# A change to a kernel

A Trainium2 kernel in Tile for eight cores. Each change is traced through the code before it is run; then its result is given, and at the end why.

## The inputs

From the reference program:

~~~python
D_MODEL = 2048
BATCH = 1
SEQ = 256
DEPTH = 1
PLE_DIM = 256
SC_WIDTH = D_MODEL // 2
SC_KERNEL = 3
CF_WIDTH = D_MODEL // 2
CF_KERNEL = 31
GLA_HEADS = 4
GLA_KEY_DIM = D_MODEL // 2
GLA_VAL_DIM = D_MODEL
GLA_DK = GLA_KEY_DIM // GLA_HEADS
GLA_DV = GLA_VAL_DIM // GLA_HEADS
GLA_GATE_RANK = 16
GLA_GATE_NORMALIZER = 16.0
GLA_CHUNK = 64
D_FF = -(-8 * D_MODEL // (3 * 256)) * 256
EPS = 1e-6
IN_SPLITS = (SC_WIDTH, SC_WIDTH, SC_WIDTH,
             CF_WIDTH, CF_WIDTH,
             GLA_KEY_DIM, GLA_KEY_DIM, GLA_VAL_DIM,
             GLA_VAL_DIM, GLA_GATE_RANK,
             D_MODEL, D_MODEL, D_MODEL)
IN_COLS = sum(IN_SPLITS)
kernel_name = "hybrid_conv_conformer_gla_trunk"
_drawn_inputs = setup_float32
def setup_float32(seed: int = 0) -> dict:
    key = jax.random.key(0)
    ks = jax.random.split(key, 24)
    nrm = lambda k, shape, scale: jax.random.normal(k, shape, jnp.float32) * scale
    gain = lambda k, shape: 1.0 + 0.05 * jax.random.normal(k, shape, jnp.float32)
    L = DEPTH
    return {
        "x": nrm(ks[0], (BATCH, SEQ, D_MODEL), 1.0),
        "p": nrm(ks[1], (DEPTH, BATCH, SEQ, PLE_DIM), 1.0),
        "g_mix": gain(ks[2], (L, D_MODEL)),
        "w_in": nrm(ks[3], (L, D_MODEL, IN_COLS), D_MODEL ** -0.5),
        "sc_conv_w": nrm(ks[4], (L, SC_KERNEL, SC_WIDTH), SC_KERNEL ** -0.5),
        "sc_conv_b": nrm(ks[5], (L, SC_WIDTH), 0.01),
        "w_sc_out": nrm(ks[6], (L, SC_WIDTH, D_MODEL), SC_WIDTH ** -0.5),
        "cf_conv_w": nrm(ks[7], (L, CF_KERNEL, CF_WIDTH), CF_KERNEL ** -0.5),
        "cf_conv_b": nrm(ks[8], (L, CF_WIDTH), 0.01),
        "cf_ln_g": gain(ks[9], (L, CF_WIDTH)),
        "cf_ln_b": nrm(ks[10], (L, CF_WIDTH), 0.01),
        "w_cf_out": nrm(ks[11], (L, CF_WIDTH, D_MODEL), CF_WIDTH ** -0.5),
        "w_gla_gk": nrm(ks[12], (L, GLA_GATE_RANK, GLA_KEY_DIM), GLA_GATE_RANK ** -0.5),
        "b_gla_gk": nrm(ks[13], (L, GLA_KEY_DIM), 0.01),
        "g_gla_norm": gain(ks[14], (L, GLA_DV)),
        "w_gla_out": nrm(ks[15], (L, GLA_VAL_DIM, D_MODEL), GLA_VAL_DIM ** -0.5),
        "w_o": nrm(ks[16], (L, D_MODEL, D_MODEL), D_MODEL ** -0.5),
        "g_ffn": gain(ks[17], (L, D_MODEL)),
        "w_gate_up": nrm(ks[18], (L, D_MODEL, 2 * D_FF), D_MODEL ** -0.5),
        "w_down": nrm(ks[19], (L, D_FF, D_MODEL), D_FF ** -0.5),
        "g_ple": gain(ks[20], (L, D_MODEL)),
        "w_ple_gate": nrm(ks[21], (L, D_MODEL, D_MODEL), D_MODEL ** -0.5),
        "w_ple": nrm(ks[22], (L, PLE_DIM, D_MODEL), PLE_DIM ** -0.5),
        "g_final": gain(ks[23], (D_MODEL,)),
    }
def setup_float32(seed=0):
    import zlib
    import numpy as np
    out = dict(_drawn_inputs(seed))
    spreads = {}
    factors = {'sc_conv_b': 21.535,
     'cf_conv_b': 8.0,
     'cf_ln_g': 3.468,
     'cf_ln_b': 33.236,
     'b_gla_gk': 8.0,
     'g_gla_norm': 4.379,
     'g_ple': 30.682,
     'g_ffn': 3.052}
    for name, (base, spread) in spreads.items():
        noise = np.random.default_rng([zlib.crc32(name.encode()), seed]).standard_normal(out[name].shape)
        drawn = base * np.exp(spread * noise) if base else spread * noise
        out[name] = __import__('jax').numpy.asarray(drawn.astype(out[name].dtype))
    for name, factor in factors.items():
        out[name] = (out[name] * factor).astype(out[name].dtype)
    return out
def setup_inputs():
    return {k: jnp.asarray(v).astype(jnp.bfloat16) for k, v in setup_float32(0).items()}
~~~

## The kernel

This version passes the check below. Parts that the changes do not touch are left out, as marked.

~~~python
import numpy as np
import concourse.bass as bass
from concourse import mybir
G8 = [list(range(8))]
BF = mybir.dt.bfloat16
F32 = mybir.dt.float32
ACT = mybir.ActivationFunctionType
ALU = mybir.AluOpType
AX = mybir.AxisListType
CORES = ("core_a", "core_b", "hbm")
PAIRS = ("core_a", "core_b")
D = 2048
T = 256
P = 128
KT = D // P
EPS = 1e-6
O_SCB, O_SCC, O_SCX, O_CFA, O_CFG = 0, 1024, 2048, 3072, 4096
# ... lines 18 to 23 stand in the diff
        "g_ffn": (None, CORES),
        "g_ple": (None, CORES),
        "g_final": (CORES,),
        "sc_conv_w": (None, None, CORES),
        "sc_conv_b": (None, CORES),
        "cf_conv_w": (None, None, CORES),
# ... lines 30 to 45 left out
def kernel(tc, ins, outs):
    nc = tc.nc
    out = outs[0]
    V, S, PE, GP = nc.vector, nc.scalar, nc.tensor, nc.gpsimd
    pid = nc.partition_id()
# ... lines 51 to 53 left out
    with ExitStack() as st:
        cst = st.enter_context(tc.sbuf_pool(name="cst", bufs=1))
        wp = st.enter_context(tc.sbuf_pool(name="wp", bufs=1))
        ap_ = st.enter_context(tc.sbuf_pool(name="act", bufs=1))
        ps = st.enter_context(tc.psum_pool(name="ps", bufs=4))
        pt = st.enter_context(tc.psum_pool(name="pt", bufs=2))
        est = ExitStack()
        ep = est.enter_context(tc.sbuf_pool(name="early", bufs=1))
        tpool = [est.enter_context(tc.sbuf_pool(name="tmpe", bufs=8))]
        nbuf = [4, 2]
        class _TP:
            def tile(self, shape, dt, name, bufs=None):
                n_ = int(np.prod(shape[1:])) * (4 if dt == F32 else 2)
                if bufs == 1:
                    return ep.tile(shape, dt, name=name)
                tag, nb = ("f16", 8) if n_ <= 16 else ("f512", nbuf[0]) if n_ <= 512 else ("f1k", nbuf[1])
                return tpool[0].tile(shape, dt, name=name, tag=tag, bufs=nb)
        tp = _TP()
        def win_slice(off, width, k0=0, k1=KT):
            return w_in[0, k0 * P:k1 * P, bass.ds(off, width)].rearrange("(k p) c -> p k c", p=P)
        def wload(dst, src):
            nc.sync.dma_start(out=dst, in_=src)
# ... lines 76 to 86 stand in the diff
        nc.scalar.dma_start(out=rows1[:], in_=ins["g_mix"][0, :].rearrange("(a b) -> a b", b=P))
        for h in range(2):
            for q_ in range(2):
                nc.sync.dma_start(out=x_sb[:, h, q_ * 1024:(q_ + 1) * 1024],
# ... lines 91 to 107 stand in the diff
        R_ = {}
        n = 0
        for nm, ap in (("cf_w", ins["cf_conv_w"][0]), ("sc_w", ins["sc_conv_w"][0]), ("sc_b", ins["sc_conv_b"][:, :]),
                       ("cf_b", ins["cf_conv_b"][:, :]),
                       ("ln_g", ins["cf_ln_g"][:, :]), ("ln_b", ins["cf_ln_b"][:, :]),
                       ("gn", ins["g_gla_norm"][0, :].rearrange("(a b) -> a b", b=P)),
                       ("g_ffn", ins["g_ffn"][0, :].rearrange("(a b) -> a b", b=P)),
                       ("g_ple", ins["g_ple"][0, :].rearrange("(a b) -> a b", b=P))):
            m = ap.shape[0]
            R_[nm] = n
            (nc.scalar if nm == "g_ple" else nc.gpsimd).dma_start(out=rows[n:n + m, :], in_=ap)
            n += m
        NR = n
# ... lines 121 to 126 left out
        wlr = cst.tile([P, KT, 16], BF, name="wlr")
        wqk, wv = part(bg0, 0, KT, 256), part(bg0, 8192, KT, 256)
        wcg, wca, wscc, wscx, wscb = [part(bg1, 2048 * i, KT, 128) for i in range(5)]
        wgo, wma, wmb = part(bg2, 0, KT, 256), part(bg2, 4096, KT, 256), part(bg2, 8192, KT, 256)
        wmc, woc, wgla = part(bg3, 0, KT, 256), part(bg3, 4096, KT, 256), part(bg3, 8192, KT, 256)
        wm = [wma, wmb, wmc]
        wload(wlr[:], win_slice(O_LR, 16))
        def load_win(dst, off):
            for k0 in (0, 8):
                wload(dst[:, k0:k0 + 8, :], win_slice(off, dst.shape[2], k0, k0 + 8))
        load_win(wqk, (pid % 2) * 1024 + head * 256 + O_Q)
        load_win(wv, pid * 256 + O_V)
# ... lines 139 to 145 stand in the diff
            for k0 in (0, 8):
                wload(t[:, k0:k0 + 8, :], src[0, k0 * P:(k0 + 8) * P, :].rearrange("(k p) c -> p k c", p=P))
        def gate(dst, src):
            V.tensor_copy(dst, src)
        bg4 = big("bg4")
        wo, wpg = part(bg4, 0, KT, 256), part(bg4, 4096, KT, 256)
# ... lines 152 to 161 stand in the diff
                cc.wait_inc(cc.sems[0], inc, acquire=[dst])
        ms_ctx = tc.manual_schedule(engines=ORDER)
        ms_ctx.__enter__()
        wps = pt.tile([P, P], F32, name="wps", tag="s0", bufs=1)
        for _ in range(56):
            PE.matmul(wps[:], lhsT=onesb[:], rhs=onesb[:], start=True, stop=True)
        gmix = cst.tile([P, KT], F32, name="gmix")
        hT = ep.tile([P, KT, T], BF, name="hT")
        ss = cst.tile([P, 2, 4], F32, name="ss")
        r0 = cst.tile([P, 2], F32, name="r0")
        dgr = ep.tile([P, 2, P], BF, name="dgr")
        CK = 31
# ... lines 174 to 194 stand in the diff
            tr = ps.tile([P, 4, P], F32, name="tr", tag="m")
            for j in range(4):
                PE.matmul(tr[:, j, :], lhsT=x_sb[:, h, (k0 + j) * P:(k0 + j + 1) * P], rhs=dgr[:, h, :],
                          start=True, stop=True)
            return tr
        def trv(h, k0, tr):
            if k0 % 8 == 0 or (h == 1 and k0 == 12):
                V.tensor_tensor(hT[:, k0:k0 + 4, h * P:(h + 1) * P], tr[:],
                                gmix[:, k0:k0 + 4].unsqueeze(2).to_broadcast([P, 4, P]), ALU.mult)
            else:
                for j in range(4):
                    S.activation(hT[:, k0 + j, h * P:(h + 1) * P], tr[:, j, :], ACT.Copy,
                                 scale=gmix[:, k0 + j:k0 + j + 1])
        sq(0, 0)
        sq(0, 1)
        V.tensor_copy(gmix[:], gm_ps[:])
        rsum(0)
        sq(1, 0)
# ... lines 213 to 228 stand in the diff
        def colmm2(w):
            z = ps.tile([P, 2, T], F32, name="zp", tag="m")
            for t_ in range(2):
                colmm(z[:, t_, :], w, t_ * P)
            return z
        lrT = cst.tile([17, T], BF, name="lrT")
        V.memset(lrT[:], 1.0)
        lp = ps.tile([16, T], F32, name="lp", tag="m")
        qkp = ps.tile([P, T], F32, name="qkp", tag="m")
        for a, b in HV:
            for k in range(KT):
                PE.matmul(lp[:, a:b], lhsT=wlr[:, k, :], rhs=hT[:, k, a:b], start=(k == 0), stop=(k == KT - 1))
            for k in range(KT):
                PE.matmul(qkp[:, a:b], lhsT=wqk[:, k, 0:P], rhs=hT[:, k, a:b], start=(k == 0), stop=(k == KT - 1))
        S.copy(lrT[0:16, :], lp[:])
        qkq = ps.tile([P, T], F32, name="qkq", tag="m")
        gp = pt.tile([P, 2, T], F32, name="gp", tag="t")
        for k in range(KT):
            PE.matmul(qkq[:], lhsT=wqk[:, k, P:2 * P], rhs=hT[:, k, :], start=(k == 0), stop=(k == KT - 1))
# ... lines 248 to 252 left out
        S.copy(qkm[:, T:2 * T], qkq[:])
        rq = xe[:, 4096:8192].rearrange("p (r f) -> p r f", r=8)
        allgather(rq, qkm[:], "R p f -> S p R f", "qk")
        kz = ep.tile([P, 2, T], BF, name="kz")
        gate(wscc[0:1, 0, 0:1], qkm[0:1, T:T + 1])
        load_win(wscc, pid * 128 + O_SCC)
        load_win(wscx, pid * 128 + O_SCX)
        load_win(wscb, pid * 128 + O_SCB)
        load_win(wgo, pid * 256 + O_G)
        load_win(wma, pid * 256 + O_MA)
        F2 = [P, 2, T]
        ab = ep.tile(F2, F32, name="ab")
# ... lines 265 to 272 stand in the diff
        bcum = ep.tile(F2, F32, name="bcum")
        for t_ in range(2):
            V.tensor_tensor_scan(bcum[:, t_, :], mn[:, t_, :], zer[:], 0.0, ALU.add, ALU.add)
        b4 = bcum[:].rearrange("p t (b s) -> p (t b) s", s=SB)
        ctr = b4[:, :, SB // 2 - 1:SB // 2]
        dd = ep.tile([P, 2 * NBK, SB], F32, name="dd")
        V.tensor_tensor(dd[:], b4, ctr.to_broadcast([P, 2 * NBK, SB]), ALU.subtract)
# ... lines 280 to 298 stand in the diff
            for k in range(KT):
                PE.matmul(vp[:, h, :], lhsT=hT[:, k, h * P:(h + 1) * P], rhs=wv[:, k, :], start=(k == 0), stop=(k == KT - 1))
        S.copy(vb[:], vp[:])
        cgp = ps.tile([P, T], F32, name="cgp", tag="m")
        colmm(cgp[:], wcg, 0)
        csig = zer
        S.activation(csig[:], cgp[:], ACT.Tanh, scale=0.5)
        u_pad = ep.tile([P, CK - 1 + T], BF, name="u_pad")
        V.memset(u_pad[:, 0:CK - 1], 0.0)
        en = ep.tile([P, 2, NBK, SB], BF, name="en")
        S.activation(en[:].rearrange("p t b s -> p (t b s)"), dd[:].rearrange("p b s -> p (b s)"), ACT.Exp, scale=-1.0 / 16)
        eq = ep.tile(F2, BF, name="eq")
# ... lines 311 to 328 left out
        P0 = ep.tile([P, T], BF, name="P0")
        P1 = ep.tile([P, P], BF, name="P1")
        s0 = pt.tile([P, T], F32, name="s0", tag="s0", bufs=1)
        s1 = pt.tile([P, P], F32, name="s1", tag="s1", bufs=1)
        for B in range(NBK):
            for t_ in range(2):
                PE.matmul(s0[:, B * SB:(B + 1) * SB], lhsT=Kp[:, t_, B * T:B * T + P],
                          rhs=Qp[:, t_, B * SB:(B + 1) * SB], start=(t_ == 0), stop=(t_ == 1))
        HB = NBK // 2
        for B in range(HB, NBK):
# ... lines 339 to 346 stand in the diff
        S.copy(scc[:], sccp[:])
        oT = mn
        st6 = cst.tile([P, 6], F32, name="st6")
        sqo = ep.tile(F2, BF, name="sqo")
        op_ = ps.tile(F2, F32, name="op_", tag="m")
        for e in range(2):
            PE.matmul(op_[:, e, :], lhsT=vb[:, 0, e * P:(e + 1) * P], rhs=P0[:], start=True, stop=False)
            PE.matmul(op_[:, e, P:T], lhsT=vb[:, 1, e * P:(e + 1) * P], rhs=P1[:], start=False, stop=True)
        V.tensor_copy(oT[:], op_[:])
        S.activation(sqo[:].rearrange("p e t -> p (e t)"), op_[:].rearrange("p e t -> p (e t)"), ACT.Square)
        cv = ps.tile([P, T], F32, name="cv", tag="m")
        for j in range(CK):
            PE.matmul(cv[:], lhsT=dgw[:, j, :], rhs=u_pad[:, j:j + T], start=(j == 0), stop=(j == CK - 1))
        sp = pt.tile([P, 6], F32, name="sp", tag="t")
# ... lines 361 to 366 left out
        S.activation(cb[:, 1, :], cv[:], ACT.Square, bias=vc("cf_b"))
        V.tensor_scalar(cacc[:], cv[:], vc("cf_b"), None, ALU.add)
        scxp = ps.tile([P, T], F32, name="scxp", tag="m")
        for k in range(KT):
            PE.matmul(scxp[:], lhsT=wscx[:, k, :], rhs=hT[:, k, :], start=(k == 0), stop=(k == KT - 1))
            if k == 7:
                for h in range(2):
                    for q_ in range(2):
                        PE.matmul(sp[:, q_ * 2 + h:q_ * 2 + h + 1], lhsT=cb[:, q_, h * P:(h + 1) * P], rhs=onesb[:, 0:1], start=True, stop=True)
                V.tensor_copy(st6[:], sp[:])
        stg = ap_.tile([P, 8, 6], F32, name="stg")
        allgather(stg[:], st6[:], "R p f -> S p R f", "st")
# ... lines 379 to 384 stand in the diff
        V.memset(s_pad[:, 0:2], 0.0)
        V.tensor_tensor(s_pad[:, 2:], scc[:], scxp[:], ALU.mult)
        sacc = tp.tile([P, T], F32, name="sacc", bufs=1)
        V.tensor_scalar(sacc[:], s_pad[:, 0:T], vc("sc_w", 0), vc("sc_b"), ALU.mult, ALU.add)
        for j in range(1, 3):
            V.scalar_tensor_tensor(sacc[:], s_pad[:, j:j + T], vc("sc_w", j), sacc[:], ALU.mult, ALU.add)
        bps = ps.tile([P, T], F32, name="bps", tag="m")
        colmm(bps[:], wscb, 0)
        msg1 = [ap_.tile([P, 4, P], BF, name=f"msg1_{h}") for h in range(2)]
        for h, (a, b) in enumerate(HV):
            V.tensor_tensor(msg1[h][:, 0, :], sacc[:, a:b], bps[:, a:b], ALU.mult)
        gz = colmm2(wgo)
        cs4 = cst.tile([P, 4], F32, name="cs4")
        V.tensor_reduce(cs4[:], stg[:, :, 0:4].rearrange("p r f -> p f r"), AX.X, ALU.add)
        mr = cst.tile([P, 6], F32, name="mr")
        mu = mr[:, 0:2]
        V.tensor_scalar(mu, cs4[:, 0:2], 1.0 / 1024, None, ALU.mult)
        mu2 = cst.tile([P, 2], F32, name="mu2")
        V.tensor_tensor(mu2[:], mu, mu, ALU.mult)
        var = cst.tile([P, 4], F32, name="var")
        V.scalar_tensor_tensor(var[:, 0:2], cs4[:, 2:4], 1.0 / 1024, mu2[:], ALU.mult, ALU.subtract)
# ... lines 406 to 412 stand in the diff
        dg = dd[:].rearrange("p b s -> p (b s)").bitcast(BF).rearrange("p (n c) -> p n c", c=P)
        for i0, i1 in ((0, 4), (6, 8), (4, 6)):
            V.tensor_tensor(dg[:, i0:i1], identb[:].unsqueeze(1).to_broadcast([P, i1 - i0, P]),
                            hl[:, i0:i1].unsqueeze(2).to_broadcast([P, i1 - i0, P]), ALU.mult)
        th = ab
        S.activation(th[:].rearrange("p e t -> p (e t)"), gz[:].rearrange("p e t -> p (e t)"), ACT.Tanh, scale=0.5)
        V.tensor_scalar(th[:], th[:], 0.5, 0.5, ALU.mult, ALU.add)
        for e in range(2):
            V.scalar_tensor_tensor(th[:, e, :], gz[:, e, :], vc("gn", e), th[:, e, :], ALU.mult, ALU.mult)
        V.tensor_tensor(oT[:], oT[:], th[:], ALU.mult)
        sm = ap_.tile([P, 3, 2, T], BF, name="sm")
# ... lines 424 to 449 left out
        for h in range(2):
            if h == 0:
                ev = xe[:, 0:4096].rearrange("p (r s t) -> p r s t", r=8, s=4)
            else:
                ev = xe[:, 4096:8192].rearrange("p (r s t) -> p r s t", r=8, s=4)
            allgather(ev.rearrange("p r s t -> p r (s t)"), msg1[h][:].rearrange("p s t -> p (s t)"),
                      "R p f -> S p R f", f"a{h}")
            y1.append(ev)
        gate(wgla[0:1, 0, 0:1], msg1[1][0:1, 1, 0:1])
        load_k16(wgla, ins["w_gla_out"])
        load_k16(wo, ins["w_o"])
        w_gu = ins["w_gate_up"]
        bgg, bgu = big("bgg"), big("bgu")
        wgu = [part(bgg, 0, KT, 704), part(bgu, 0, KT, 704)]
        pid704 = pid * 704
        FC = 384
        def load_gu(j, i, kh):
            c0, c1 = ((0, FC), (FC, 704))[j]
# ... lines 468 to 483 stand in the diff
            for c in range(2):
                for k in range(KT):
                    PE.matmul(mz[:, c, :], lhsT=wmc[:, k, c * P:(c + 1) * P], rhs=hT[:, k, a:b], start=(k == 0), stop=(k == KT - 1))
            mt = tp.tile([P, 2, P], BF, name="mth")
# ... lines 488 to 499 stand in the diff
            msg2 = ap_.tile([P, 2, P], BF, name=f"msg2_{h}")
            ups = [ps.tile([P, 3, P], F32, name="up", tag="m") for c in range(2)]
            for c in range(2):
                cs = slice(c * P, (c + 1) * P)
                for i in range(2):
                    for r in range(8):
                        PE.matmul(ups[c][:, i, :], lhsT=woc[:, i * 8 + r, cs], rhs=ev[:, r, i, :], start=(r == 0), stop=(r == 7))
            for c in range(2):
                cs = slice(c * P, (c + 1) * P)
                for r in range(8):
                    for e in range(2):
                        PE.matmul(ups[c][:, 2, :], lhsT=wgla[:, r * 2 + e, cs], rhs=ev[:, r, 2 + e, :],
                                  start=(r == 0 and e == 0), stop=(r == 7 and e == 1))
            ts = []
            for c in range(2):
# ... lines 515 to 519 left out
                ts.append(t1)
            for c in range(2):
                t3 = tp.tile([P, P], F32, name="t3")
                V.tensor_tensor(t3[:], ups[c][:, 2, :], sm[:, 2, c, a:b], ALU.mult)
                V.tensor_tensor(msg2[:, c, :], ts[c][:], t3[:], ALU.add)
            ev2 = gbuf[:, h, 0:2048].rearrange("p (r f) -> p r f", r=8)
            allgather(ev2, msg2[:].rearrange("p s t -> p (s t)"), "R p f -> S p R f", f"b{h}")
            g2.append(ev2)
            if h == 0:
                gate(wgu[0][0:1, 8, 0:1], msg2[0:1, 1, 0:1])
                load_gu(0, 0, 1)
                mhalf_gate(1)
        est.close()
        lp_ = st.enter_context(tc.sbuf_pool(name="late", bufs=1, reuse_waits="tile"))
        nbuf[:] = [8, 3]
        tpool[0] = st.enter_context(tc.sbuf_pool(name="tmpl", bufs=8, reuse_waits="tile"))
        x1 = lp_.tile([P, 2, T], F32, name="x1")
# ... lines 537 to 569 stand in the diff
            for c in range(2):
                xp_ = ps.tile([P, P], F32, name="xp_", tag="m")
                for k in range(KT):
                    PE.matmul(xp_[:], lhsT=wo[:, k, c * P:(c + 1) * P], rhs=g2[h][:, k // 2, (k % 2) * P:(k % 2 + 1) * P],
# ... lines 574 to 604 stand in the diff
        msg4s = [[lp_.tile([P, 3, P], BF, name=f"msg4_{h}{j}") for j in range(2)] for h in range(2)]
        ev4s = [xe[:, 0:6144], lp_.tile([P, 6144], BF, name="ev4_1")[:]]
        for h in range(2):
            V.memset(msg4s[h][1][64:128, 2, :], 0.0)
        def ffn_half(h, j):
            msg4, R1 = msg4s[h][j], R1s[h]
            ev4 = ev4s[h][:, j * 3072:(j + 1) * 3072].rearrange("p (r s t) -> p r s t", r=8, s=3)
            def evac(i, gsrc, usrc, np_):
                g_ = tp.tile([P, P], F32, name="g_")
                V.tensor_tensor(g_[:np_, :], gsrc, R1[:np_, :], ALU.mult)
                s_ = tp.tile([P, P], F32, name="s_")
                S.activation(s_[:np_, :], g_[:np_, :], ACT.Silu)
                u_ = tp.tile([P, P], F32, name="u_")
                if np_ == P:
                    V.tensor_tensor(u_[:], usrc, R1[:], ALU.mult)
                else:
                    S.copy(u_[0:64, :], usrc)
                    V.tensor_tensor(u_[0:64, :], u_[0:64, :], R1[0:64, :], ALU.mult)
                V.tensor_tensor(msg4[:np_, i, :], s_[:np_, :], u_[:np_, :], ALU.mult)
            if j == 0:
# ... lines 625 to 632 stand in the diff
                    evac(i, FG[:, i, :], FU[:], P)
                    if h == 1 and i == 0:
                        S.copy(wrem[:, :, 0:64], wgu[0][:, :, 640:704])
                        V.tensor_copy(wrem[:, :, 64:128], wgu[1][:, :, 640:704])
            else:
                for i in (0, 2, 1):
                    FG = ps.tile([P, P], F32, name="FG1", tag="m")
# ... lines 640 to 647 left out
            allgather(ev4.rearrange("p r s t -> p r (s t)"), msg4[:].rearrange("p s t -> p (s t)"),
                      "R p f -> S p R f", f"d{h}{j}")
            g4[h].append(ev4)
        g4 = [[], []]
        bgd = big("bgd")
        wdn = part(bgd, 0, 48, 256)
        wdv = ins["w_down"][0].rearrange("(r f) c -> f r c", f=704)
        def load_dn(b_):
            n_ = 128 if b_ < 5 else 64
            wload(wdn[0:n_, b_ * 8:b_ * 8 + 8, :], wdv[b_ * P:b_ * P + n_, :, :])
        ffn_half(0, 0)
# ... lines 659 to 665 stand in the diff
            load_dn(b_)
        ffn_half(0, 1)
        gate(wpg[0:1, 0, 0:1], msg4s[0][1][0:1, 1, 0:1])
        load_k16(wpg, ins["w_ple_gate"])
        ffn_half(1, 1)
        x2 = lp_.tile([P, 2, T], F32, name="x2")
        x2s = [lp_.tile([P, 256], F32, name=f"x2s_{h}") for h in range(2)]
# ... lines 673 to 682 stand in the diff
            dps = [ps.tile([P, P], F32, name="dp_", tag="m") for c in range(2)]
            for j in range(2):
                for c in range(2):
                    cs = slice(c * P, (c + 1) * P)
                    for i in range(3):
                        for r in range(8):
                            if j == 1 and i == 2:
                                PE.matmul(dps[c][:], lhsT=wdn[0:64, 40 + r, cs], rhs=g4[h][1][0:64, r, 2, :], start=False, stop=(r == 7))
                            else:
# ... lines 692 to 746 stand in the diff
~~~

## The check

Each version is built for the chip and then run in the instruction-level simulator with its race detector on. The run must end, and the outputs must be finite and agree with the reference within bounds. A version can fail by a data race, a semaphore race, a deadlock, NaN or inf, wrong values, a read of memory that it has not written, or a refusal by the build. The simulator fills memory that was never written with NaN and refuses most reads of bytes that still belong to an earlier tile. Tile gives a tile its slot at its first write; tiles of one tag take their slots in the order in which the code first writes them, while other ready work may be reordered; a deadlock over slots is found when the kernel is built.

## Change 1, to the kernel above

~~~diff
--- before.py
+++ after.py
@@ -18,6 +18,7 @@
 O_Q, O_K, O_V, O_G, O_LR = 5120, 6144, 7168, 9216, 11264
 O_MA, O_MB, O_MC = 11280, 13328, 15376
 SUB = 32
+RD = float(D) ** -0.5
 NB = T // SUB
 def input_shard_spec():
     return {
@@ -76,11 +77,13 @@
         ident_np = np.eye(P, dtype=np.float32)
         tri_np = np.triu(np.ones((P, P), np.float32))
         itab = nc.inline_tensor(ident_np.astype(mybir.dt.np(BF)), name="itab")
-        ctab = nc.inline_tensor(np.concatenate([ident_np, tri_np, np.ones((P, P), np.float32)], axis=1), name="ctab")
+        ctab = nc.inline_tensor(np.concatenate([tri_np, np.ones((P, P), np.float32)], axis=1).astype(mybir.dt.np(BF)), name="ctab")
         identb = cst.tile([P, P], BF, name="identb")
         rows1 = cst.tile([KT, P], BF, name="rows1")
         wgk = cst.tile([17, 256], BF, name="wgk")
-        cf32 = cst.tile([P, 3 * P], F32, name="cf32")
+        mask0 = cst.tile([P, 2 * P], BF, name="mask0")
+        ident32 = cst.tile([P, P], F32, name="ident32")
+        ones32 = cst.tile([P, P], F32, name="ones32")
         xe = ap_.tile([P, 4 * D], BF, name="xe")
         x_sb = xe[:, 0:2 * D].rearrange("p (h d) -> p h d", h=2)
         nc.scalar.dma_start(out=identb[:], in_=itab[:])
@@ -91,17 +94,14 @@
                                   in_=ins["x"][0, h * P:(h + 1) * P, q_ * 1024:(q_ + 1) * 1024])
         nc.scalar.dma_start(out=wgk[0:16, :], in_=ins["w_gla_gk"][0])
         nc.scalar.dma_start(out=wgk[16:17, :], in_=ins["b_gla_gk"][:, :])
-        ident32 = cf32[:, 0:P]
-        tri32 = cf32[:, P:2 * P]
-        mask0 = cf32[:, P:3 * P]
-        ones32 = cf32[:, 2 * P:3 * P]
+        V.memset(ones32[:], 1.0)
         onesb = cst.tile([P, P], BF, name="onesb")
         V.memset(onesb[:], 1.0)
-        mhalf = cst.tile([P, 4], F32, name="mhalf")
-        V.memset(mhalf[:], -0.5)
         NBK = 4
         SB = T // NBK
         KW = NBK * T
+        mhalf = cst.tile([P, 4], F32, name="mhalf")
+        V.memset(mhalf[:], -0.5)
         Kp = ep.tile([P, 2, KW + T], BF, name="Kp")
         V.memset(Kp[:], 0.0)
         rows = cst.tile([64, P], BF, name="rows")
@@ -139,7 +139,7 @@
         load_win(wcg, pid * 128 + O_CFG)
         load_win(wca, pid * 128 + O_CFA)
         x_own = ep.tile([P, 2, 256], BF, name="x_own")
-        p_sb = ep.tile([P, 2, 256], BF, name="p_sb")
+        p_sb = cst.tile([P, 2, 256], BF, name="p_sb")
         gfin = cst.tile([P, 256], BF, name="gfin")
         w_ple = cst.tile([P, 2, 256], BF, name="w_ple")
         def load_k16(t, src):
@@ -152,10 +152,8 @@
         HV = [(0, P), (P, T)]
         def vc(nm, i=0):
             return vec[:, R_[nm] + i:R_[nm] + i + 1]
-        def rsqrt(dst, ss, n_, scale):
-            t = tp.tile([P, 4], F32, name="rs_t")
-            V.tensor_scalar(t[:, :n_], ss, scale, EPS, ALU.mult, ALU.add)
-            GP.tensor_tensor(dst, t[:, :n_], mhalf[:, :n_], ALU.pow)
+        def rsqrt(dst, ms):
+            return GP.scalar_tensor_tensor(dst, ms, EPS, mhalf[:, 0:ms.shape[1]], ALU.add, ALU.pow)
         def allgather(dst, src, pat, stream):
             with tc.collective(replica_groups=G8, shared_outs=[dst], sems=1, stream=stream) as cc:
                 inc = cc.remote_dma_broadcast_einops(dst, src, remote_sem=cc.sems[0], repeat=pat)
@@ -174,21 +172,19 @@
         gbuf = ap_.tile([P, 2, 2112], BF, name="gbuf")
         gflat = gbuf[:].rearrange("p a b -> p (a b)")
         dgw = gflat[:, 0:CK * P].rearrange("p (k c) -> p k c", c=P)
-        rst_ = tp.tile([P, 2], F32, name="rst_", bufs=1)
         rsm = tp.tile([P, 2], F32, name="rsm", bufs=1)
         HD = D // 2
         gm_ps = pt.tile([P, KT], BF, name="gm_ps", tag="t")
         PE.transpose(gm_ps[:], rows1[:], identb[:KT, :KT])
         def sq(h, q_):
             o = q_ * HD
-            V.scalar_tensor_tensor(gflat[:, 0:HD // 2], x_sb[:, h, o:o + HD // 2], 1.0, x_sb[:, h, o:o + HD // 2],
+            V.scalar_tensor_tensor(gflat[:, 0:HD // 2], x_sb[:, h, o:o + HD // 2], 1.0 / D, x_sb[:, h, o:o + HD // 2],
                                    ALU.mult, ALU.mult, accum_out=ss[:, h, q_ * 2:q_ * 2 + 1])
-            S.activation(gflat[:, HD:HD + HD // 2], x_sb[:, h, o + HD // 2:o + HD], ACT.Square,
+            S.activation(gflat[:, HD:HD + HD // 2], x_sb[:, h, o + HD // 2:o + HD], ACT.Square, scale=RD,
                          accum_out=ss[:, h, q_ * 2 + 1:q_ * 2 + 2])
         def rsum(h):
             V.tensor_reduce(rsm[:, h:h + 1], ss[:, h, :], AX.X, ALU.add)
-            V.tensor_scalar(rst_[:, h:h + 1], rsm[:, h:h + 1], 1.0 / D, EPS, ALU.mult, ALU.add)
-            return GP.tensor_tensor(r0[:, h:h + 1], rst_[:, h:h + 1], mhalf[:, 0:1], ALU.pow)
+            return rsqrt(r0[:, h:h + 1], rsm[:, h:h + 1])
         def diag(h):
             V.tensor_scalar(dgr[:, h, :], identb[:], r0[:, h:h + 1], None, ALU.mult)
         def trg(h, k0):
@@ -213,16 +209,21 @@
         diag(0)
         trs = [trg(0, k0) for k0 in range(0, KT, 4)]
         sq(1, 1)
+        pw_i = rsum(1)
         trv(0, 0, trs[0])
-        pw_i = rsum(1)
+        diag(1)
         trv(0, 8, trs[2])
-        diag(1)
         trv(0, 4, trs[1])
         trv(0, 12, trs[3])
-        for k0 in range(0, KT, 4):
-            trv(1, k0, trg(1, k0))
+        trs = [trg(1, k0) for k0 in range(0, KT, 4)]
+        v_ps = pt.tile([P, 64], BF, name="v_ps", tag="t")
+        PE.transpose(v_ps[:, :NR], rows[:NR, :], identb[:NR, :NR])
+        vec = cst.tile([P, 64], F32, name="vec")
+        for i_, k0 in enumerate(range(0, KT, 4)):
+            trv(1, k0, trs[i_])
+        V.tensor_copy(vec[:, :NR], v_ps[:, :NR])
         with tc.issue_after(getattr(pw_i, "ins", pw_i)):
-            nc.gpsimd.dma_start(out=cf32[:], in_=ctab[:])
+            nc.gpsimd.dma_start(out=mask0[:], in_=ctab[:])
         def colmm(dst, w, c0):
             for k in range(KT):
                 PE.matmul(dst, lhsT=w[:, k, c0:c0 + P], rhs=hT[:, k, :], start=(k == 0), stop=(k == KT - 1))
@@ -265,8 +266,10 @@
         mn = ep.tile(F2, F32, name="mn")
         V.tensor_scalar(mn[:], gp[:], 0.0, None, ALU.min)
         V.scalar_tensor_tensor(ab[:], mn[:], 2.0, gp[:], ALU.mult, ALU.subtract)
+        S.preload_act_table_set("natural_log_exp_and_others")
         S.activation(ab[:], ab[:], ACT.Exp)
         S.activation(ab[:], ab[:], ACT.Ln, bias=1.0)
+        S.preload_act_table_set("exp_and_others")
         V.tensor_tensor(mn[:], mn[:], ab[:], ALU.subtract)
         zer = ep.tile([P, T], F32, name="zer")
         GP.memset(zer[:], 0.0)
@@ -280,19 +283,10 @@
         V.tensor_scalar(dd[:], dd[:], 960.0, -960.0, ALU.min, ALU.max)
         bc16 = cst.tile([P, 2 * NBK], F32, name="bc16")
         V.tensor_scalar(bc16[:], ctr.rearrange("p a o -> p (a o)"), 1.0 / 16, None, ALU.mult)
-        v_ps = pt.tile([P, 64], BF, name="v_ps", tag="t")
-        PE.transpose(v_ps[:, :NR], rows[:NR, :], identb[:NR, :NR])
-        vec = cst.tile([P, 64], F32, name="vec")
-        V.tensor_copy(vec[:, :NR], v_ps[:, :NR])
         for c0 in range(0, CK, 4):
             c1 = min(CK, c0 + 4)
-            dg_i = GP.tensor_tensor(dgw[:, c0:c1, :], identb[:].unsqueeze(1).to_broadcast([P, c1 - c0, P]),
+            GP.tensor_tensor(dgw[:, c0:c1, :], identb[:].unsqueeze(1).to_broadcast([P, c1 - c0, P]),
                              vec[:, R_["cf_w"] + c0:R_["cf_w"] + c1].unsqueeze(2).to_broadcast([P, c1 - c0, P]), ALU.mult)
-        with tc.issue_after(getattr(dg_i, "ins", dg_i)):
-            nc.gpsimd.dma_start(out=x_own[:], in_=ins["x"][0, :, bass.ds(pid * 256, 256)].rearrange("(h p) c -> p h c", p=P))
-            nc.gpsimd.dma_start(out=p_sb[:], in_=ins["p"][0, 0].rearrange("(h p) c -> p h c", p=P))
-            nc.gpsimd.dma_start(out=gfin[:], in_=ins["g_final"][:].unsqueeze(0).to_broadcast([P, 256]))
-            nc.gpsimd.dma_start(out=w_ple[:], in_=ins["w_ple"][0].rearrange("(k p) c -> p k c", p=P))
         vb = ep.tile([P, 2, 256], BF, name="vb")
         vp = ps.tile([P, 2, 256], F32, name="vp", tag="m")
         for h in range(2):
@@ -339,8 +333,8 @@
             for t_ in range(2):
                 PE.matmul(s1[:, (B - HB) * SB:(B - HB + 1) * SB], lhsT=Kp[:, t_, B * T + P:B * T + 2 * P],
                           rhs=Qp[:, t_, B * SB:(B + 1) * SB], start=(t_ == 0), stop=(t_ == 1))
-        V.scalar_tensor_tensor(P0[:], s0[:], 1e30, mask0, ALU.min, ALU.mult)
-        V.scalar_tensor_tensor(P1[:], s1[:], 1e30, tri32, ALU.min, ALU.mult)
+        V.scalar_tensor_tensor(P0[:], s0[:], 1e30, mask0[:], ALU.min, ALU.mult)
+        V.scalar_tensor_tensor(P1[:], s1[:], 1e30, mask0[:, 0:P], ALU.min, ALU.mult)
         sccp = ps.tile([P, T], F32, name="sccp", tag="m")
         colmm(sccp[:], wscc, 0)
         scc = tp.tile([P, T], F32, name="scc", bufs=1)
@@ -379,6 +373,7 @@
         gate(wmb[0:1, 0, 0:1], st6[0:1, 0:1])
         load_win(wmb, pid * 256 + O_MB)
         load_win(wmc, pid * 256 + O_MC)
+        wload(x_own[:], ins["x"][0, :, bass.ds(pid * 256, 256)].rearrange("(h p) c -> p h c", p=P))
         wload(woc[:, 0:8, :], ins["w_sc_out"][0].rearrange("(k p) c -> p k c", p=P))
         wload(woc[:, 8:16, :], ins["w_cf_out"][0].rearrange("(k p) c -> p k c", p=P))
         s_pad = ep.tile([P, 2 + T], F32, name="s_pad")
@@ -406,7 +401,7 @@
         go2 = cst.tile([P, 2], F32, name="go2")
         V.tensor_reduce(go2[:], stg[:, bass.ds(head * 2, 2), 4:6].rearrange("p r f -> p f r"), AX.X, ALU.add)
         V.tensor_scalar(var[:, 2:4], go2[:], 1.0 / 512, None, ALU.mult)
-        rsqrt(mr[:, 2:6], var[:], 4, 1.0)
+        rsqrt(mr[:, 2:6], var[:])
         hl = tp.tile([P, 8], BF, name="hl")
         V.tensor_copy(hl[:, 0:6], mr[:])
         V.tensor_tensor(hl[:, 6:8], mr[:, 0:2], hl[:, 0:2], ALU.subtract)
@@ -468,16 +463,19 @@
             wload(wgu[i][:, kh * 8:kh * 8 + 8, c0:c1],
                   w_gu[0, kh * 1024:(kh + 1) * 1024, bass.ds(pid704 + i * 5632 + c0, c1 - c0)].rearrange("(k p) c -> p k c", p=P))
         load_gu(0, 0, 0)
+        wload(p_sb[:], ins["p"][0, 0].rearrange("(h p) c -> p h c", p=P))
+        wload(gfin[:], ins["g_final"][:].unsqueeze(0).to_broadcast([P, 256]))
+        wload(w_ple[:], ins["w_ple"][0].rearrange("(k p) c -> p k c", p=P))
         mgate(1)
         xoT = cst.tile([P, 2, T], F32, name="xoT")
-        pT = ep.tile([P, 2, T], BF, name="pT")
-        xp = pt.tile([P, 4, T], BF, name="xp", tag="t")
-        for i, src in enumerate((x_own, p_sb)):
+        pT = cst.tile([P, 2, T], BF, name="pT")
+        def tr4(src, dst):
+            xp = pt.tile([P, 2, T], BF, name="xp", tag="t")
             for c in range(2):
                 for h in range(2):
-                    PE.transpose(xp[:, i * 2 + c, h * P:(h + 1) * P], src[:, h, c * P:(c + 1) * P], identb[:])
-        S.copy(xoT[:], xp[:, 0:2, :])
-        S.copy(pT[:], xp[:, 2:4, :])
+                    PE.transpose(xp[:, c, h * P:(h + 1) * P], src[:, h, c * P:(c + 1) * P], identb[:])
+            S.copy(dst[:], xp[:])
+        tr4(x_own, xoT)
         def mhalf_gate(h):
             a, b = HV[h]
             mz = ps.tile([P, 2, P], F32, name="mzh", tag="m")
@@ -488,12 +486,6 @@
             S.activation(mt[:], mz[:], ACT.Tanh, scale=0.5)
             V.tensor_scalar(sm[:, 2, :, a:b], mt[:], 0.5, 0.5, ALU.mult, ALU.add)
         mhalf_gate(0)
-        pw = ap_.tile([P, 2, 256], F32, name="pw")
-        for h in range(2):
-            pp = pt.tile([P, 256], F32, name="pp", tag="t")
-            for c in range(2):
-                PE.matmul(pp[:], lhsT=pT[:, c, h * P:(h + 1) * P], rhs=w_ple[:, c, :], start=(c == 0), stop=(c == 1))
-            S.mul(pw[:, h, :], pp[:], 0.5)
         g2 = []
         for h, (a, b) in enumerate(HV):
             ev = y1[h]
@@ -537,33 +529,36 @@
         class Send:
             def __init__(self, xv, gname, h, stream):
                 self.xv, self.gname, self.h, self.stream = xv, gname, h, stream
-                self.msgf = lp_.tile([P, 129], F32, name=f"msg{stream}_{h}")
-                self.msg = self.msgf[:].bitcast(BF)
+                self.msg = lp_.tile([P, 2, P], BF, name=f"msg{stream}_{h}")
                 self.sq = lp_.tile([P, 2, P], BF, name=f"sq{stream}_{h}")
+                self.st = lp_.tile([P, 1], F32, name=f"st{stream}_{h}")
+                self.st8 = lp_.tile([P, 8], F32, name=f"st8{stream}_{h}")
             def put(self, c):
                 a, b = HV[self.h]
-                S.activation(self.sq[:, c, :], self.xv[:, c, a:b], ACT.Square)
-                V.tensor_scalar(self.msg[:, c * P:(c + 1) * P], self.xv[:, c, a:b], vc(self.gname, c), None, ALU.mult)
+                V.tensor_scalar(self.msg[:, c, :], self.xv[:, c, a:b], vc(self.gname, c), None, ALU.mult)
+                S.activation(self.sq[:, c, :], self.xv[:, c, a:b], ACT.Square, scale=RD)
             def go(self, dst):
+                allgather(dst, self.msg[:].rearrange("p c t -> p (c t)"), "R p f -> S p R f", f"{self.stream}{self.h}")
+                return dst
+            def stat(self):
                 sp = pt.tile([P, 1], F32, name="sp", tag="t")
                 for c in range(2):
                     PE.matmul(sp[:], lhsT=self.sq[:, c, :], rhs=onesb[:, 0:1], start=(c == 0), stop=(c == 1))
-                V.tensor_copy(self.msgf[:, 128:129], sp[:])
-                allgather(dst, self.msgf[:], "R p f -> S p R f", f"{self.stream}{self.h}")
-                return dst
+                V.tensor_copy(self.st[:], sp[:])
+                allgather(self.st8[:].unsqueeze(2), self.st[:], "R p f -> S p R f", f"s{self.stream}{self.h}")
+            def rs(self):
+                s8 = tp.tile([P, 1], F32, name="s8")
+                V.tensor_reduce(s8[:], self.st8[:], AX.X, ALU.add)
+                r = tp.tile([P, 1], F32, name="rr")
+                rsqrt(r[:], s8[:])
+                return r
         def g4buf(nm):
-            return lp_.tile([P, 8, 129], F32, name=nm, tag="g4", bufs=2)[:]
+            return lp_.tile([P, 8, 260], BF, name=nm, tag="g4", bufs=2)[:, :, 0:256]
         def gslot(i):
-            return gbuf[:, i, 0:2064].bitcast(F32).rearrange("p (r f) -> p r f", r=8)
-        def recv_r(ev):
-            s8 = tp.tile([P, 1], F32, name="s8")
-            V.tensor_reduce(s8[:], ev[:, :, 128], AX.X, ALU.add)
-            r = tp.tile([P, 1], F32, name="rr")
-            rsqrt(r[:], s8[:], 1, 1.0 / D)
-            return r
-        def bview(ev):
-            return ev.rearrange("p r f -> p (r f)").bitcast(BF).rearrange("p (r f) -> p r f", r=8)
+            return gbuf[:, i, 0:2048].rearrange("p (r f) -> p r f", r=8)
         g3 = []
+        cs_ = []
+        g3d = [g4buf("ev3_0"), g4buf("ev3_1")]
         prev = None
         for h, (a, b) in enumerate(HV):
             snd = Send(x1, "g_ffn", h, "c")
@@ -574,31 +569,38 @@
                               start=(k == 0), stop=(k == KT - 1))
                 V.tensor_tensor(x1[:, c, a:b], xp_[:], xoT[:, c, a:b], ALU.add)
                 snd.put(c)
+            g3.append(snd.go(g3d[h]))
+            cs_.append(snd)
             if h == 0:
-                g3.append(snd.go(g4buf("ev3_0")))
-                gate(wgu[1][0:1, 0, 0:1], snd.msgf[0:1, 128:129])
+                gate(wgu[1][0:1, 0, 0:1], snd.msg[0:1, 1, 0:1])
                 load_gu(0, 1, 0)
                 load_gu(0, 1, 1)
-            prev = snd
-        g3.append(prev.go(g4buf("ev3_1")))
-        gate(wgu[0][0:1, 0, FC:FC + 1], prev.msgf[0:1, 128:129])
+                tr4(p_sb, pT)
+                pw = lp_.tile([P, 2, 256], BF, name="pw")
+                for h in range(2):
+                    pp = pt.tile([P, 256], F32, name="pp", tag="t")
+                    for c in range(2):
+                        PE.matmul(pp[:], lhsT=pT[:, c, h * P:(h + 1) * P], rhs=w_ple[:, c, :], start=(c == 0), stop=(c == 1))
+                    S.mul(pw[:, h, :], pp[:], 0.5)
+                snd.stat()
+        gate(wgu[0][0:1, 0, FC:FC + 1], snd.msg[0:1, 1, 0:1])
         for i in range(2):
             for kh in range(2):
                 load_gu(1, i, kh)
         wrem = lp_.tile([P, KT, P], BF, name="wrem")
         R1s = [lp_.tile([P, P], F32, name=f"R1_{h}") for h in range(2)]
         def ffn_r(h):
-            r1 = recv_r(g3[h])
+            r1 = cs_[h].rs()
             dg = tp.tile([P, P], F32, name="dg")
-            V.tensor_scalar(dg[:], ident32, r1[:], None, ALU.mult)
+            V.tensor_scalar(dg[:], ident32[:], r1[:], None, ALU.mult)
             return dg
         def ffn_b(h, dg):
             bp = pt.tile([P, P], F32, name="bp", tag="t")
-            PE.matmul(bp[:], lhsT=ones32, rhs=dg[:], start=True, stop=True)
+            PE.matmul(bp[:], lhsT=ones32[:], rhs=dg[:], start=True, stop=True)
             S.copy(R1s[h][:], bp[:])
-        dgs = {0: ffn_r(0)}
+        dgs = {}
         def ffmm(fp, h, w, cs):
-            evb = bview(g3[h])
+            evb = g3[h]
             for k in range(KT):
                 PE.matmul(fp, lhsT=w[:, k, cs], rhs=evb[:, k // 2, (k % 2) * P:(k % 2 + 1) * P],
                           start=(k == 0), stop=(k == KT - 1))
@@ -625,8 +627,11 @@
                 FG = ps.tile([P, 3, P], F32, name="FG", tag="m")
                 for i in range(3):
                     ffmm(FG[:, i, :], h, wgu[0], slice(i * P, (i + 1) * P))
-                    if i == 1:
-                        ffn_b(h, dgs[h])
+                    if i == 0:
+                        if h == 0:
+                            cs_[1].stat()
+                        dgs[h] = ffn_r(h)
+                ffn_b(h, dgs[h])
                 for i in range(3):
                     FU = ps.tile([P, P], F32, name="FU", tag="m")
                     ffmm(FU[:], h, wgu[1], slice(i * P, (i + 1) * P))
@@ -659,7 +664,6 @@
         gate(wdn[0:1, 0, 0:1], msg4s[0][0][0:1, 2, 0:1])
         for b_ in range(3):
             load_dn(b_)
-        dgs[1] = ffn_r(1)
         ffn_half(1, 0)
         gate(wdn[0:1, 24, 0:1], msg4s[1][0][0:1, 2, 0:1])
         for b_ in range(3, 6):
@@ -673,10 +677,11 @@
         def x2tr(h):
             x2t = ps.tile([P, 256], F32, name="x2t", tag="m")
             for c in range(2):
-                PE.transpose(x2t[:, c * P:(c + 1) * P], x2[:, c, HV[h][0]:HV[h][1]], ident32)
+                PE.transpose(x2t[:, c * P:(c + 1) * P], x2[:, c, HV[h][0]:HV[h][1]], ident32[:])
             S.copy(x2s[h][:], x2t[:])
             V.tensor_tensor(x2s[h][:], x2s[h][:], pw[:, h, :], ALU.add)
         g5 = []
+        es_ = []
         prev = None
         for h, (a, b) in enumerate(HV):
             snd = Send(x2, "g_ple", h, "e")
@@ -692,55 +697,67 @@
                                 PE.matmul(dps[c][:], lhsT=wdn[:, (j * 3 + i) * 8 + r, cs], rhs=g4[h][j][:, r, i, :],
                                           start=(j == 0 and i == 0 and r == 0), stop=False)
                         if j == 0 and i == 1 and c == 0 and prev is not None:
-                            g5.append(prev.go(gslot(0)))
+                            prev.stat()
                             x2tr(0)
                     if j == 1:
                         V.tensor_tensor(x2[:, c, a:b], dps[c][:], x1[:, c, a:b], ALU.add)
                         snd.put(c)
+            g5.append(snd.go(gslot(h)))
+            es_.append(snd)
             prev = snd
-        def plemm(h):
-            gp_ = ps.tile([P, 256], F32, name="gp_", tag="m")
+        def plemm(h, gp_, c0, c1):
             for k in range(KT):
-                PE.matmul(gp_[:], lhsT=bview(g5[h])[:, k // 2, (k % 2) * P:(k % 2 + 1) * P], rhs=wpg[:, k, :],
+                PE.matmul(gp_, lhsT=g5[h][:, k // 2, (k % 2) * P:(k % 2 + 1) * P], rhs=wpg[:, k, c0:c1],
                           start=(k == 0), stop=(k == KT - 1))
                 if h == 0 and k == 10:
-                    g5.append(prev.go(gslot(1)))
+                    es_[1].stat()
                     x2tr(1)
-            return gp_
-        def ple_fin(h, gp_, rh):
-            a, b = HV[h]
-            th = tp.tile([P, 256], F32, name="thp")
-            S.activation(th[:], gp_[:], ACT.Tanh, scale=rh[:])
-            V.tensor_tensor(th[:], th[:], pw[:, h, :], ALU.mult)
-            x3 = tp.tile([P, 256], F32, name="x3")
-            V.tensor_tensor(x3[:], th[:], x2s[h][:], ALU.add)
-            msg6f = lp_.tile([P, 129], F32, name=f"msg6_{h}")
-            msg6 = msg6f[:].bitcast(BF)
-            V.tensor_tensor(msg6[:, 0:256], x3[:], gfin[:], ALU.mult)
-            sqx = tp.tile([P, 256], BF, name="sqx")
-            S.activation(sqx[:], x3[:], ACT.Square, accum_out=msg6f[:, 128:129])
-            ev6 = g4buf(f"ev6_{h}")
-            allgather(ev6, msg6f[:], "R p f -> S p R f", f"f{h}")
-            return ev6
+        m6 = [lp_.tile([P, 130], F32, name=f"msg6_{h}") for h in range(2)]
+        ev6s = [lp_.tile([P, 8, 130], F32, name=f"ev6_{h}", tag="g4", bufs=2) for h in range(2)]
+        def ple_fin(h, gp_, rh, c0, c1, j):
+            n_ = c1 - c0
+            th = tp.tile([P, n_], BF, name="thp")
+            S.activation(th[:], gp_, ACT.Tanh, scale=rh[:])
+            t = tp.tile([P, n_], BF, name="thw")
+            V.tensor_tensor(t[:], th[:], pw[:, h, c0:c1], ALU.mult)
+            x3 = tp.tile([P, n_], F32, name="x3")
+            V.tensor_tensor(x3[:], t[:], x2s[h][:, c0:c1], ALU.add)
+            sqx = tp.tile([P, n_], BF, name="sqx")
+            S.activation(sqx[:], x3[:], ACT.Square, scale=RD, accum_out=m6[h][:, 128 + j:129 + j])
+            V.tensor_tensor(m6[h][:].bitcast(BF)[:, c0:c1], x3[:], gfin[:, c0:c1], ALU.mult)
         def rhalf(h):
-            r2 = recv_r(g5[h])
+            r2 = es_[h].rs()
             rh = tp.tile([P, 1], F32, name="rh")
             V.tensor_scalar(rh[:], r2[:], 0.5, None, ALU.mult)
             return rh
-        def finish(h, ev6):
+        def finish(h):
             a, b = HV[h]
-            r3 = recv_r(ev6)
+            ev6 = ev6s[h]
+            s8 = tp.tile([P, 1], F32, name="s8f")
+            V.tensor_reduce(s8[:], ev6[:, :, 128:130], AX.XY, ALU.add)
+            r3 = tp.tile([P, 1], F32, name="r3")
+            rsqrt(r3[:], s8[:])
+            eb6 = ev6[:].rearrange("p r f -> p (r f)").bitcast(BF).rearrange("p (r f) -> p r f", r=8)
             ob = xe[:, 6144 * (1 - h):6144 * (1 - h) + 2048].rearrange("p (r f) -> p r f", r=8)
-            V.tensor_scalar(ob[:, 0:4, :], bview(ev6)[:, 0:4, 0:256], r3[:], None, ALU.mult)
-            S.activation(ob[:, 4:8, :], bview(ev6)[:, 4:8, 0:256], ACT.Copy, scale=r3[:])
-            nc.sync.dma_start(out=out[0, a:b, 0:1024], in_=ob[:, 0:4, :].rearrange("p r f -> p (r f)"))
-            nc.scalar.dma_start(out=out[0, a:b, 1024:2048], in_=ob[:, 4:8, :].rearrange("p r f -> p (r f)"))
+            for j0, j1 in ((0, 3), (3, 6)):
+                V.tensor_scalar(ob[:, j0:j1, :], eb6[:, j0:j1, 0:256], r3[:], None, ALU.mult)
+            S.activation(ob[:, 6:8, :], eb6[:, 6:8, 0:256], ACT.Copy, scale=r3[:])
+            for j0, j1, q_ in ((0, 3, nc.sync), (3, 6, nc.sync), (6, 8, nc.scalar)):
+                q_.dma_start(out=out[0, a:b, j0 * 256:j1 * 256], in_=ob[:, j0:j1, :].rearrange("p r f -> p (r f)"))
+        def send6(h):
+            allgather(ev6s[h][:], m6[h][:], "R p f -> S p R f", f"f{h}")
+        V.memset(m6[0][:, 129:130], 0.0)
         rh0 = rhalf(0)
-        gp0 = plemm(0)
-        f0 = ple_fin(0, gp0, rh0)
+        gp0 = ps.tile([P, 256], F32, name="gp0", tag="m")
+        plemm(0, gp0[:], 0, 256)
+        ple_fin(0, gp0[:], rh0, 0, 256, 0)
+        send6(0)
         rh1 = rhalf(1)
-        gp1 = plemm(1)
-        f1 = ple_fin(1, gp1, rh1)
-        finish(0, f0)
-        finish(1, f1)
+        for j in range(2):
+            gp1 = ps.tile([P, P], F32, name="gp1", tag="m")
+            plemm(1, gp1[:], j * P, (j + 1) * P)
+            ple_fin(1, gp1[:], rh1, j * P, (j + 1) * P, j)
+        send6(1)
+        finish(0)
+        finish(1)
         ms_ctx.__exit__(None, None, None)
~~~

### Trace

1. Hunks in order.
- Header: adds `RD = float(D) ** -0.5`.
- Constants: `ctab` becomes bf16 [tri, ones], 256 columns. `cf32` is replaced by `mask0` (BF, 256 columns), `ident32` (F32, 128) and `ones32` (F32, 128).
- Views of `cf32` removed; `V.memset(ones32[:], 1.0)` added; `mhalf` moved a few lines down.
- `p_sb` moves from `ep` to `cst`.
- `rsqrt` becomes one GpSimd `scalar_tensor_tensor`.
- `sq`/`rsum`: the 1/D scale is folded in.
- `pw_i`, `diag(1)`, the `trg(1, ..)` group and `v_ps`/`vec` are reordered; the `ctab` DMA now targets `mask0`.
- Two ACT table preloads added.
- Four late-input DMAs leave GpSimd and go through `wload`.
- P0/P1 masks; `var` rsqrt; `tr4`; `pw` moved into the x1 loop.
- `Send` is split into `go` (bf16 data) and `stat` (F32 statistic); `g4buf`, `gslot` become bf16.
- FFN, down, PLE and final parts follow this split; new `m6`, `ev6s`, `send6`.

2. Constants: who writes each new name before its first read? `mask0`: `nc.gpsimd.dma_start(out=mask0[:], in_=ctab[:])`, [128, 256] bf16 on both sides, no cast. `ones32`: `V.memset(ones32[:], 1.0)`. `identb`: `nc.scalar.dma_start(out=identb[:], in_=itab[:])`. These three have writers.

3. `ident32 = cst.tile([P, P], F32, name="ident32")`: which line writes it? In the old text it was `cf32[:, 0:P]`, and the bytes came from `nc.gpsimd.dma_start(out=cf32[:], in_=ctab[:])` with `ident_np` as the first third of `ctab`. The new `ctab` concatenates only `tri_np` and ones, and its DMA lands in `mask0`, a different tile. Going through every added line, the name appears at the allocation, in `V.tensor_scalar(dg[:], ident32[:], r1[:], ...)` and in `PE.transpose(x2t..., x2[...], ident32[:])`. All of these except the allocation read. No added line copies `identb` into it, and no printed unchanged line names it.

4. Could an omitted line write it? Omitted lines are the same in both versions. Nothing printed points to such a write, and the verdict rests on printed lines. As printed, the tile has no writer.

5. Where the read is met: `ffn_half(0, 0)` with j == 0. At i == 0, h == 0: `cs_[1].stat()`, then `dgs[0] = ffn_r(0)`. That runs `rs()`, then the VectorE multiply of `ident32` [128,128] by r1. Nothing printed has written the identity there, so this reads a tile that was never written. Followed further, `dg` would go through the ones matmul into `R1s[0]`, so every column of R1 would be spoiled. The second use, in `x2tr(0)`, comes later.

6. Masks: P0 = min(s0, 1e30) * mask0 uses 256 columns tri|ones; P1 uses `mask0[:, 0:P]`, which is tri. This matches the old `mask0 = cf32[:, P:3P]` and `tri32`. VectorE takes one PSUM input and one SBUF input; legal.

7. `rsqrt`: (ms + EPS) pow -0.5 on GpSimd, all operands in SBUF. `mhalf` is [P,4]; widths used are 1 and 4. Is the scale lost anywhere? `sq` multiplies by 1/D on VectorE; the Square with scale RD gives x²/D. `put` uses RD too. `var` was called with scale 1.0 before. The values agree.

8. Order in the first stage: `pw_i = rsum(1)` follows `sq(1, 1)`, and `diag(1)` follows it before the `trg(1, ..)` group. `trs` of half 0 holds four "m" tiles; half 1 needs four more, and the `trv(0, ..)` readers of all four are issued before. No slot cycle appears. `v_ps` takes a "t" slot after `gm_ps`; `vec` is written before the `dgw` products read it.

9. Moved inputs: `x_own` is loaded through sync before `tr4(x_own, xoT)`; `p_sb`, `gfin`, `w_ple` after `load_gu(0, 0, 0)`, before `tr4(p_sb, pT)`. `p_sb` and `pT` are in `cst`, so `est.close()` does not release them before this late use. Closed by the pool change.

10. The inner `for h in range(2)` around `pw` shadows h, ending at 1. After it in that trip only `snd.stat()` runs, which uses `self.h` = 0; the outer loop resets h to 1 next. Harmless.

11. `Send.go` sends 256 bf16 per rank into [P,8,256]. `g4buf` is [P,8,260] BF = 4160 bytes; `ev6s` is [P,8,130] F32 = 4160 bytes, the same tag with 2 slots. `ev3_0` and `ev3_1` are last read in the FFN matmuls, and the `ev6s` writes come after the PLE stage. `gslot` is 8 x 256 = 2048 of 2112. `st8` [P,8] receives one float per rank.

12. Statistics: h = 0 `stat()` is called in the x1 loop, h = 1 inside `ffn_half(0, 0)`, before `ffn_r(1)` in `ffn_half(1, 0)`. For "e": `prev.stat()` during h = 1's down matmuls, and `es_[1].stat()` at k == 10 of `plemm(0)`; `rhalf(1)` is later. All reads have a writer.

13. `m6`: for h = 0, column 128 comes from `ple_fin` and column 129 from `V.memset(m6[0][:, 129:130], 0.0)`; for h = 1, j = 0 and 1 fill 128 and 129. Bf16 columns 0:256 cover F32 0:128. All 130 are written before `send6`. `finish` sums [P,8,2] over XY into one column. Output columns 0:768, 768:1536, 1536:2048 are complete.

14. Weighing: the reordering, the split statistics and the final assembly close. The one certain fault is `ident32`, whose source bytes left with `cf32` while its readers stayed. It is reached on every schedule, first in `ffn_r(0)`. Non-finite results would be only its consequence, so the forecast is a read of never-written memory.

Verdict before the run: it reads memory that it has not written, or goes out of bounds (chance of passing: 4 in 100).

### Result

The version was refused by the build.

~~~text
ValueError: I-247: Engine Pool is invalid for TensorScalarPtr instruction. Must be DVE. A scalar_tensor_tensor runs only on the Vector engine (DVE), and the compiler refuses the program. Use nc.vector.scalar_tensor_tensor
~~~

## Trying a fix

The message refuses a TensorScalarPtr instruction on engine Pool, because `scalar_tensor_tensor` runs only on the Vector engine. The one printed call on GpSimd is in the new `rsqrt`: `GP.scalar_tensor_tensor(dst, ms, EPS, mhalf[:, 0:ms.shape[1]], ALU.add, ALU.pow)`. The change made it by fusing a VectorE add of EPS with a GpSimd `tensor_tensor` pow. Step 7 checked only operands and values. `rsum(0)` calls it first in the code. A repair can split the two operations again: VectorE adds EPS into a temporary and `GP.tensor_tensor` raises it to -0.5. Mending the helper serves every caller, keeps the folded 1/D, and still returns the GpSimd instruction for `issue_after`. Separately, step 3's `ident32` has no printed writer; a VectorE copy from `identb` supplies it.

~~~diff
--- before.py
+++ after.py
@@ -96,4 +96,5 @@
         nc.scalar.dma_start(out=wgk[16:17, :], in_=ins["b_gla_gk"][:, :])
         V.memset(ones32[:], 1.0)
+        V.tensor_copy(ident32[:], identb[:])
         onesb = cst.tile([P, P], BF, name="onesb")
         V.memset(onesb[:], 1.0)
@@ -154,5 +155,8 @@
             return vec[:, R_[nm] + i:R_[nm] + i + 1]
         def rsqrt(dst, ms):
-            return GP.scalar_tensor_tensor(dst, ms, EPS, mhalf[:, 0:ms.shape[1]], ALU.add, ALU.pow)
+            n_ = ms.shape[1]
+            t = tp.tile([P, 4], F32, name="rs_t")
+            V.tensor_scalar(t[:, :n_], ms, EPS, None, ALU.add)
+            return GP.tensor_tensor(dst, t[:, :n_], mhalf[:, :n_], ALU.pow)
         def allgather(dst, src, pat, stream):
             with tc.collective(replica_groups=G8, shared_outs=[dst], sems=1, stream=stream) as cc:
~~~

The add and the pow use instruction forms that the passing kernel already used on these engines. `rs_t` takes 16 bytes per partition in the existing eight-buffer tag `f16`, with short lives, so no slot cycle appears. Zeros and ones survive bf16, so the copied identity is exact. The remaining risk lies in lines the build had not reached: the table preloads, the one-float broadcasts, the XY reduction and the space total. Chance of passing: 77 in 100.

The patched version was refused by the build.

~~~text
ValueError: Not enough space for pool "tmpl" with 7.25 kb per partition, max_allocated=0 in MemoryType.SB. There was 6.84375 kb per partition left
Pool allocated at kernel.py:531
~~~

### A second try, on top of the first

The run shows no Pool refusal any more, so the first fault is gone and a space fault that it hid now shows. Pool `tmpl` asks for 7.25 kb: 8 x 32 bytes for `f16`, 8 x 512 for `f512` and 3 x 1024 for `f1k`, 7424 bytes. The message leaves 6.84375 kb, 7008 bytes, so 416 are missing. `rs_t` adds none to its tag. The change moved `p_sb` and `pT`, 1024 bytes each, from the closed pool `early` into `cst`, while `pw` shrank by only 1024; the split messages and `g4` add some more. It also made `thp` and `sqx` at most 512 bytes, so among the printed late tiles only `x3` of half 0 still uses `f1k`. Giving `f1k` two buffers frees 1024 bytes and keeps the late inputs where they outlive `early`.

~~~diff
--- before.py
+++ after.py
@@ -528,5 +528,5 @@
         est.close()
         lp_ = st.enter_context(tc.sbuf_pool(name="late", bufs=1, reuse_waits="tile"))
-        nbuf[:] = [8, 3]
+        nbuf[:] = [8, 2]
         tpool[0] = st.enter_context(tc.sbuf_pool(name="tmpl", bufs=8, reuse_waits="tile"))
         x1 = lp_.tile([P, 2, T], F32, name="x1")
~~~

`tmpl` falls to 6400 bytes, or 6.25 kb, inside the 6.84375 kb left, with 608 bytes to spare. One printed late tile takes `f1k`, so two slots should bring no cycle. The early pool was opened with its own counts and is untouched. What remains open is whatever the space refusal hid: slot order in the other pools, the one-float broadcasts, the races around reused buffers and the values. Chance of passing: 77 in 100.

The patched version passed the check.

The run confirms that both refusals are gone: the version builds and passes the whole check, in the simulator and not on a chip. The patch cures both faults and gives up the fused `rsqrt` instruction and one late `f1k` buffer. The `ident32` copy was not tested alone, so no run shows that it was needed. The second cause errs on `sqx`: the old `sqx = tp.tile([P, 256], BF, name="sqx")` already took 512 bytes.

## Why change 1 failed

The rule that decides the first refusal comes from the build: `scalar_tensor_tensor` belongs to VectorE alone, whatever the shapes, dtypes or memories of its operands. The earlier `rsqrt` and `rsum` kept to it by adding EPS on `V.tensor_scalar` and leaving only a `tensor_tensor` pow on GpSimd.

The second refusal has its own rule: pools that are open together share a fixed space per partition. `p_sb` and `pT` used to lie in `early`, which `est.close()` releases before the late pools open; in `cst` they stay and count against them.

On a chip. The build refuses this version, so no program exists and nothing reaches a chip.

On a chip. The build refuses this version, so no program exists and nothing reaches a chip.

The trace in hindsight. Step 7 went wrong. It stated "(ms + EPS) pow -0.5 on GpSimd, all operands in SBUF" and checked memory, widths and scaling, but assumed that the engine has the fused instruction. The printed code gave a warning: every other `scalar_tensor_tensor` shown is issued from `V`.

Steps 3 to 5, on `ident32` without a printed writer, describe a possible separate fault; whether it is real rests on the left-out lines. The build stopped first, so that read was never run. The patched version writes the tile from `identb`, which closes it whatever the left-out lines hold. Step 14 was false in calling that read the one certain fault and in saying that it is reached on every schedule, since a build refusal precedes any read. The verdict foresaw a failure but named the wrong kind.

Step 9 was right that the pool change keeps `p_sb` and `pT` alive, but it called the matter closed without adding up what that costs the late pools. Step 11 was false in placing the `ev6s` writes after the PLE stage: `send6(0)` stands before the PLE matmuls of half 1. That does no harm, because the FFN matmuls that read `ev3_0` and `ev3_1` come earlier still.

To carry over. When a change fuses two instructions into a `scalar_tensor_tensor`, check that the engine it is issued from accepts that instruction: the build refuses it on GpSimd and requires VectorE. Do this before ranking faults that only a run could meet. When it also moves a tile into a pool that stays open longer, add up the space of the pools opened later.
